# A change to a kernel

A Trainium2 kernel in raw Bass. Each change is traced through the code before it is run; then its result is given, and at the end why.

## The inputs

From the reference program:

~~~python
D_MODEL = 1024
BATCH = 1
SEQ = 128
DEPTH = 1
DEC_BATCH = 1
DEC_SEQ = 512
PAST_LEN = 256
GRID_W = 64
ATT_WIDTH = D_MODEL // 2
CONV_WIDTH = D_MODEL - ATT_WIDTH
HEAD_DIM = 64
N_ATT_HEADS = ATT_WIDTH // HEAD_DIM
CONV_K = 3
WIN_ROWS_MAX = 8
WIN_COLS = 16
COL_BLOCK = 16
KEY_SPAN = COL_BLOCK + WIN_COLS
N_COL_BLOCKS = GRID_W // COL_BLOCK
CTX_Q_BLOCK = 128
N_GROUPS = 4
EXPERTS_PER_GROUP = 4
N_EXPERTS = N_GROUPS * EXPERTS_PER_GROUP
TOP_K = 2
D_EXPERT = D_MODEL // 4
ALPHA = (2 * DEPTH) ** 0.25
BETA = (8 * DEPTH) ** -0.25
LN_EPS = 1e-5
NEG_INF = -1e30
kernel_name = "hybrid_natten_shortconv_hmoe_diffusion_step"
_drawn_inputs = setup_inputs
def setup_inputs(seed: int = 0) -> dict:
    key = jax.random.key(seed)
    ks = jax.random.split(key, 22)
    D = D_MODEL
    mix = ATT_WIDTH + CONV_WIDTH
    def nrm(k, shape, s):
        return s * jax.random.normal(k, shape, jnp.float32)
    return {
        "x_prompt": nrm(ks[0], (BATCH, SEQ, D), 1.0),
        "x_sample": nrm(ks[1], (DEC_BATCH, DEC_SEQ, D), 1.0),
        "cache_k": nrm(ks[2], (DEC_BATCH, DEPTH, N_ATT_HEADS, PAST_LEN, HEAD_DIM), 1.0),
        "cache_v": nrm(ks[3], (DEC_BATCH, DEPTH, N_ATT_HEADS, PAST_LEN, HEAD_DIM), 1.0),
        "c": nrm(ks[4], (DEC_BATCH, D), 1.0),
        "c_ctx": nrm(ks[5], (D,), 1.0),
        "w_ada": nrm(ks[6], (DEPTH, D, 6 * D), 0.5 * D ** -0.5),
        "b_ada": nrm(ks[7], (DEPTH, 6 * D), 0.02),
        "w_in": nrm(ks[8], (DEPTH, D, 3 * ATT_WIDTH + 3 * CONV_WIDTH), D ** -0.5),
        "conv_w": nrm(ks[9], (DEPTH, CONV_K, CONV_WIDTH), CONV_K ** -0.5),
        "rpb": nrm(ks[10], (DEPTH, N_ATT_HEADS, 2 * WIN_ROWS_MAX - 1, 2 * WIN_COLS - 1), 0.1),
        "w_out": nrm(ks[11], (DEPTH, mix, D), BETA * mix ** -0.5),
        "ln1_g": 1.0 + nrm(ks[12], (DEPTH, D), 0.02),
        "ln1_b": nrm(ks[13], (DEPTH, D), 0.02),
        "w_router_group": nrm(ks[14], (DEPTH, D, N_GROUPS), D ** -0.5),
        "b_router_group": nrm(ks[15], (DEPTH, N_GROUPS), 0.01),
        "w_router_expert": nrm(ks[16], (DEPTH, D, N_EXPERTS), D ** -0.5),
        "b_router_expert": nrm(ks[17], (DEPTH, N_EXPERTS), 0.01),
        "w_expert_in": nrm(ks[18], (DEPTH, N_EXPERTS, D, 2 * D_EXPERT), D ** -0.5),
        "w_expert_out": nrm(ks[19], (DEPTH, N_EXPERTS, D_EXPERT, D), BETA * D_EXPERT ** -0.5),
        "ln2_g": 1.0 + nrm(ks[20], (DEPTH, D), 0.02),
        "ln2_b": nrm(ks[21], (DEPTH, D), 0.02),
    }
def setup_inputs(seed=0):
    import zlib
    import numpy as np
    out = dict(_drawn_inputs(seed))
    spreads = {}
    factors = {'cache_k': 8.0,
     'cache_v': 6.845,
     'rpb': 64.0,
     'ln1_g': 2.789,
     'b_router_group': 159.06,
     'b_router_expert': 45.259,
     'ln2_g': 25.804,
     'ln2_b': 23.994,
     'ln1_b': 3.844}
    for name, (base, spread) in spreads.items():
        noise = np.random.default_rng([zlib.crc32(name.encode()), seed]).standard_normal(out[name].shape)
        drawn = base * np.exp(spread * noise) if base else spread * noise
        out[name] = __import__('jax').numpy.asarray(drawn.astype(out[name].dtype))
    for name, factor in factors.items():
        out[name] = (out[name] * factor).astype(out[name].dtype)
    return out
~~~

## The kernel

This version passes the check below. Parts that the changes do not touch are left out, as marked.

~~~python
import concourse.bass as bass
from concourse import mybir
from contextlib import ExitStack
def build(nc, ins, outs):
    fp32 = mybir.dt.float32
    fp32r = mybir.dt.float32r
    bf16 = mybir.dt.bfloat16
    i32 = mybir.dt.int32
    ALU = mybir.AluOpType
    ACT = mybir.ActivationFunctionType
    AX = mybir.AxisListType
    NS = ins["x_sample"].shape[1]
# ... lines 13 to 15 left out
    P = 128
    KD = D // P
    NT = TOK // P
    TS = NS // P
# ... lines 20 to 50 left out
    C_ID, C_TRI, C_MASK = 0, P, 2 * P
# ... lines 52 to 60 left out
    C_END = C_SEL + 2
    ctx = ExitStack()
    with ctx:
# ... lines 64 to 74 left out
        const = sb("const", [P, C_END])
# ... lines 76 to 86 left out
        PS = ctx.enter_context(nc.psum_tensor("PS", [P, 8, 512], fp32))
        ones = rows
        ident = const[:, C_ID:C_ID + P]
        back = const[:, C_BACK:C_BACK + P]
        tri = const[:, C_TRI:C_TRI + P]
        sel = const[:, C_SEL:C_SEL + 2]
        mask3 = const[:, C_MASK:C_MASK + 3 * SPAN].rearrange("p (a k) -> p a k", a=3)
# ... lines 94 to 105 left out
        x_nat = g1[:, :].rearrange("p (t d) -> p t d", t=NT)
        qT = g1[:, 0:HP * TOK].rearrange("p (m t) -> p m t", m=HP)
        kT = g1[:, HP * TOK:2 * HP * TOK].rearrange("p (m t) -> p m t", m=HP)
        x1 = x_nat
        x_strip = [x_nat[:, :, k * P:(k + 1) * P] for k in range(KD // 2)]
# ... lines 111 to 153 left out
        before = uni[:, 7984:7984 + 2 * NE].rearrange("p (b e) -> p b e", b=2)
        both = uni[:, 8016:8016 + 2 * NE].rearrange("p (b e) -> p b e", b=2)
# ... lines 156 to 223 left out
        s_xt = sem("x_transposed")
# ... lines 225 to 227 left out
        s_hp = sem("h_modulated_prompt")
# ... lines 229 to 353 left out
        def acc_read(eng, i):
            if i < 4:
                eng.wait_ge(s_acc_a, i + 1)
            elif i < 12:
                eng.wait_ge(s_acc_d, i - 3)
            else:
                eng.wait_ge(s_acc_a, i - 7)
        def w_used(eng, i):
            eng.wait_ge(s_acc, SUM0[i + 1])
        def overflow_chunks(eng):
            eng.wait_ge(s_over, 1)
            return eng.value_load(over_i[0:1, 0:1], min_val=0, max_val=MORE)
        def ada_bank(a):
            return (5, 6, 7, 4)[a]
        def sum_banks(i):
            return ((5, 6), (0, 1), (2, 3), (4, 7))[i] if i < 4 else (2 * (i % 2), 2 * (i % 2) + 1)
        T_ORDER = [NT - 1] + list(range(NT - 1))
        H2 = NT + 1
        def cond_of(t):
            return 1 if t == NT - 1 else 0
        OUT_BANK = [2 * ((n + 1) % 2) for n in range(NT)]
        def out_rows(t):
            return outs["y_prompt"][0] if t == NT - 1 else outs["y_sample"][0][t * P:(t + 1) * P, :]
        @block.sync
        def _(sp):
            sp.wait_ge(s_rpz, 1)
            sp.dma_start(rows[96:104, :], ins["c"][0].rearrange("(k c) -> k c", c=P)).then_inc(s_small, 16)
            sp.dma_start(rows[104:112, :], ins["c_ctx"].rearrange("(k c) -> k c", c=P)).then_inc(s_small, 16)
            sp.dma_start(rows[0:48, :], ins["b_ada"][0].rearrange("(s c) -> s c", c=P)).then_inc(s_small, 16)
            sp.dma_start(rows[64:76, :], ins["conv_w"][0].rearrange("k (m c) -> (k m) c", c=P)).then_inc(s_small, 16)
            def load_chunk(c, halves=(0, 1)):
                b, old = SLOT[c], LAST[c]
                for h in halves:
                    if old is not None and old[0] == "w":
                        sp.wait_ge(s_wlo, 2 * old[1] + h + 1)
                    elif old is not None and old[1] < NEAR:
                        sp.wait_ge(s_ada, 2 * old[1] + h + 1)
                    elif old is not None:
                        sp.wait_ge(s_adl, 2 * KD * (old[1] - NEAR) + KD * (h + 1))
                    sp.dma_start(raw_slot(b)[:, 4 * h:4 * h + 4, :], chunk_src(*c)[:, 4 * h:4 * h + 4, :]).then_inc(s_raw[b][h], 16)
            def mod_vector(dst, v, j):
                sp.dma_start(dst.rearrange("p (s c) -> p s c", s=KD),
                             dap(mod_dram, (v * KD * 2 + j) * P, [[0, P], [2 * P, KD], [1, P]])).then_inc(s_vec[j], 16)
            def load_third(a, h):
                sp.dma_start(raw_3[:, 4 * h:4 * h + 4, :], chunk_src("a", a)[:, 4 * h:4 * h + 4, :]).then_inc(s_raw3[h], 16)
            def load_x(h):
# ... lines 400 to 410 stand in the diff
                sp.wait_ge(s_ada, 3 + h)
                load_third(3, h)
            load_chunk(("w", 0), (1,))
            for c in STREAM[3:]:
                load_chunk(c)
            sp.wait_ge(s_wlo, 2 * (NW - 1))
            for b in range(2):
                sp.wait_ge(s_vout[b], 16 * (TS // 2))
            for n, step in ((0, 3), (1, 1)):
                for j in range(2):
                    for r in range(4):
                        src = dap(v_dram, ((4 * j + r) * GRID + KEY0[n]) * AW,
                                  [[AW, SPAN], [(KEY0[n + step] - KEY0[n]) * AW, 2], [1, AW]])
                        sp.dma_start(vblk[SPAN * r:SPAN * r + SPAN, 2 * n + j:2 * (n + step) + j + 1:2 * step, :],
                                     src).then_inc(s_vb, 16)
            sp.wait_ge(s_wlo, E0)
            sp.wait_ge(s_clo, 4)
            sp.wait_ge(s_mrd, 16)
            mod_vector(gate_a[1], 0, 1)
            mod_vector(lin_a[1], 2, 1)
            sp.dma_start(ln1_g, dap(ins["ln1_g"], 0, [[0, P], [1, D]])).then_inc(s_vec[1], 16)
            sp.dma_start(ln1_b, dap(ins["ln1_b"], 0, [[0, P], [1, D]])).then_inc(s_vec[1], 16)
            mod_vector(gate_a[0], 0, 0)
            mod_vector(lin_a[0], 2, 0)
            sp.wait_ge(s_yz, 32)
            sp.wait_ge(s_o, NV)
            sp.wait_ge(s_kps, 1)
            sp.dma_start(x1[:, NT - 1, :], ins["x_prompt"][0]).then_inc(s_xr[1], 16)
            mod_vector(lin_b[1], 1, 1)
            mod_vector(lin_b[0], 1, 0)
            sp.dma_start(x1[:, 0:TS, :], ins["x_sample"][0].rearrange("(t p) d -> p t d", p=P)).then_inc(s_xr[0], 16)
            def expert_in(e, h):
                slot = e % 2
                if h == 0 or e < 2:
                    sp.wait_ge(s_wlo, e + E0 - 1)
                else:
                    sp.wait_ge(s_wlp, e - 1)
                if e == 1:
                    sp.wait_ge(s_h2, 1 if h == 0 else H2)
                src = we_in[e].rearrange("(k p) n -> p k n" if e == 0 else "(p k) n -> p k n", p=P)
                sp.dma_start(raw_slot(slot)[:, 4 * h:4 * h + 4, :], src[:, 4 * h:4 * h + 4, :]).then_inc(s_raw[slot][h], 16)
            def expert_out(e):
                slot = e % 2
                if e < 2:
                    sp.wait_ge(s_h2, H2)
                    sp.wait_ge(s_h2t, NT)
# ... lines 457 to 504 left out
        def _(pool):
# ... lines 506 to 607 left out
                    nc.gpsimd.memset(small[:, 102:103], 0.0).then_inc(s_gi, 1)
            pool.wait_ge(s_pre, 16 * (NT - 1))
            for n, t in enumerate(T_ORDER[:-1]):
                pool.wait_ge(s_fin, n + 1)
                pool.dma_start(out_rows(t), fin_y[:, n, 1, :], accum_op=ALU.add).then_inc(s_done, 16)
        @block.scalar
        def _(act):
            act.dma_start(const[:, :], ins["const"]).then_inc(s_const, 16)
            act.wait_ge(s_small, 64)
            nc.scalar.activation(silu_t[96:112, :], rows[96:112, :], ACT.Exp, scale=-1.0).then_inc(s_silu, 1)
            def split_hi(i, halves=(0, 1)):
                if halves[0] == 0 and i >= 2:
                    w_used(act, i - 2)
                for h in halves:
                    raw_full(act, ("w", i), h)
                    half = slice(h * 4 * CH, (h + 1) * 4 * CH)
                    nc.scalar.activation(w_hi[:, i % 2, half], raw[:, SLOT["w", i], half], ACT.Copy).then_inc(s_whi, 1)
            def mod_copy(a):
                act.wait_ge(s_ada, 2 * a + 2)
                if a >= 2:
                    act.wait_ge(s_at0, a - 1)
                nc.scalar.activation(mod_row[:, a % 2, :], PS[:, ada_bank(a), :], ACT.Copy).then_inc(s_ar, 1)
            def modulate(k):
                act.wait_ge(s_mod, 1 + k // 4)
                if k >= 2:
                    act.wait_ge(s_hhi, k - 1)
                    act.wait_ge(s_hlo, k - 1)
                if k < 4:
                    act.wait_ge(s_xt, k + 1)
                    x_s, x_p = PS[:, k, :].rearrange("p (t c) -> p t c", t=TS), PS[:, 4, k * P:(k + 1) * P]
                else:
                    act.wait_ge(s_xc, k - 2)
                    x_s, x_p = x_strip[k - 4][:, 0:TS, :], x_strip[k - 4][:, TS, :]
                nc.scalar.activation(h_tmp[:, k % 2, 0:NS].rearrange("p (t c) -> p t c", t=TS), x_s, ACT.Identity,
                                     bias=modc[:, k, 0:1], scale=modc[:, 8 + k, 0:1]).then_inc(s_h, 1)
                nc.scalar.activation(h_tmp[:, k % 2, NS:TOK], x_p, ACT.Identity,
                                     bias=modc[:, k, 1:2], scale=modc[:, 8 + k, 1:2]).then_inc(s_hp, 1)
            def keep_x(g):
                act.wait_ge(s_xt, 5 + g)
                if g == 0:
                    nc.scalar.activation(x_nat[:, TS, 0:CH], PS[:, 7, :], ACT.Copy).then_inc(s_xc, 1)
                else:
                    nc.scalar.activation(x_strip[g - 1][:, 0:TS, :], PS[:, 3 - g % 2, :].rearrange("p (t c) -> p t c", t=TS),
                                         ACT.Copy).then_inc(s_xc, 1)
            split_hi(0, (0,))
            mod_copy(0)
# ... lines 654 to 668 stand in the diff
                               ap=[[NT * D, P], [-CB, r1 - r0], [P, NB], [-1, CB]])
            def evac(i):
                act.wait_ge(s_acc, i + 1)
                w = max(j for j in range(6) if SUM0[j] <= i)
                m = i - SUM0[w]
                b, b1 = sum_banks(i)
                if w == 0:
                    nc.scalar.activation(conv_y[:, m, 1:1 + HALF], PS[:, b, 0:HALF], ACT.Copy)
                    nc.scalar.activation(conv_y[:, m, 1 + HALF:1 + NS], PS[:, b1, 0:NS - HALF], ACT.Copy)
                    nc.scalar.activation(conv_y[:, m, 2 + NS:2 + TOK], PS[:, b1, NS - HALF:HALF], ACT.Copy).then_inc(s_acc_a, 1)
                elif w == 4:
                    r0 = HALF // GRID
                    nc.scalar.activation(q_back(m, 0, r0), PS[:, b, 0:HALF].rearrange("p (r n c) -> p r n c", n=NB, c=CB),
                                         ACT.Copy, scale=DH ** -0.5)
                    nc.scalar.activation(q_back(m, r0, ROWS), PS[:, b + 1, 0:NS - HALF].rearrange("p (r n c) -> p r n c", n=NB, c=CB),
                                         ACT.Copy, scale=DH ** -0.5)
                    nc.scalar.activation(qT[:, m, NS:TOK], PS[:, b + 1, NS - HALF:HALF], ACT.Copy,
                                         scale=DH ** -0.5).then_inc(s_acc_a, 1)
                elif w == 5:
                    nc.scalar.activation(kT[:, m, 0:HALF], PS[:, b, 0:HALF], ACT.Copy)
                    nc.scalar.activation(kT[:, m, HALF:TOK], PS[:, b + 1, 0:HALF], ACT.Copy).then_inc(s_acc_a, 1)
                else:
                    t = m
                    if t >= 2:
                        act.wait_ge(s_vout[t % 2], 16 * (t // 2))
                    else:
                        act.wait_ge(s_bd, 16)
                    nc.scalar.activation(stage[:, t % 2, :], PS[:, b, :], ACT.Copy).then_inc(s_acc_a, 1)
                    act.wait_ge(s_acc_a, i - 7)
                    if t < TS:
                        act.dma_start(v_dram[t * P:(t + 1) * P, :], stage[:, t % 2, :]).then_inc(s_vout[t % 2], 16)
                    else:
                        act.dma_start(outs["new_v"][0, 0].rearrange("h s d -> s h d"),
                                      stage[:, t % 2, :].rearrange("p (h d) -> p h d", h=HEADS)).then_inc(s_cache, 16)
            for w in range(6):
                first, end = SUM0[w], SUM0[w + 1]
                for m in range(end - first):
                    if w not in (1, 2):
                        evac(first + m)
                    if w == 5 and m == 0:
                        act.wait_ge(s_at0, NA)
                        nc.scalar.activation(late_row, PS[:, 6, 0:256], ACT.Copy).then_inc(s_ar, 1)
                    if w == 5 and m == 2:
                        act.wait_ge(s_mrow, 1)
                        nc.scalar.activation(cols[0:64, :], PS[0:64, 7, 0:P], ACT.Copy).then_inc(s_mrs, 1)
# ... lines 714 to 953 left out
        def _(dve):
# ... lines 955 to 960 left out
            link(V.memset(cond[:, :, :], 0.0))
            dve.wait_ge(s_silu, 1)
            link(V.tensor_scalar(silu_t[96:112, :], silu_t[96:112, :], 1.0, None, ALU.add))
            link(V.reciprocal(silu_t[96:112, :], silu_t[96:112, :]))
            V.tensor_tensor(rows[96:112, :], rows[96:112, :], silu_t[96:112, :], ALU.mult).then_inc(s_silu, 1)
            dve.wait_ge(s_rows, 1)
            V.tensor_copy(cols[:, :], PS[:, 7, 0:P]).then_inc(s_silu, 1)
            dve.wait_ge(s_silu, 3)
            V.tensor_copy(cond[:, :, 0:2], cols[:, 96:96 + 2 * KD].rearrange("p (j k) -> p k j", j=2)).then_inc(s_silu, 1)
            link(V.tensor_scalar(cols[:, 8:16], cols[:, 8:16], 1.0, None, ALU.add))
            def split_lo(i, halves=(0, 1)):
                for h in halves:
                    half = slice(h * 4 * CH, (h + 1) * 4 * CH)
                    dve.wait_ge(s_whi, 2 * i + h + 1)
                    V.tensor_tensor(w_lo[:, i % 2, half], raw[:, SLOT["w", i], half], w_hi[:, i % 2, half].bitcast(fp32),
                                    ALU.subtract).then_inc(s_wlo, 1)
            def mod_columns(u):
                dve.wait_ge(s_at0, 2 * u + 2)
                src = PS[:, 7, 0:32].rearrange("p (v u s j) -> p v u s j", v=2, u=2, s=4)
                dst = modc[:, 0:16, :].rearrange("p (v u s) j -> p v u s j", v=2, u=2)
                bias = cols[:, 0:16].rearrange("p (v u s) -> p v u s", v=2, u=2)
                V.tensor_tensor(dst[:, :, u], src[:, :, u], bias[:, :, u].unsqueeze(3).to_broadcast([P, 2, 4, 2]),
                                ALU.add).then_inc(s_mod, 1)
            def round_h(k):
                dve.wait_ge(s_h, k + 1)
                dve.wait_ge(s_hp, k + 1)
                V.tensor_copy(h_hi[:, k, :], h_tmp[:, k % 2, :]).then_inc(s_hhi, 1)
                dve.wait_ge(s_hhi, k + 1)
                V.tensor_tensor(h_lo[:, k, :], h_tmp[:, k % 2, :], h_hi[:, k, :].bitcast(fp32), ALU.subtract).then_inc(s_hlo, 1)
            def late_ada(a, h):
                b = a % 2
                dve.wait_ge(s_raw[1][h], 16 * NTH["a", a])
                if h == 0 and a >= NEAR + 2:
                    dve.wait_ge(s_at0, a - 1)
                for k in range(4 * h, 4 * h + 4):
                    for j in range(2):
                        acc, w = ada_sum[b][:, j, :], raw_slot(1)[:, k, :]
                        if k == 0:
                            V.tensor_scalar(acc, w, cond[:, k, j:j + 1], None, ALU.mult).then_inc(s_adl, 1)
                        else:
                            dve.wait_ge(s_adl, 2 * KD * (a - NEAR) + 2 * k + j - 1)
                            V.scalar_tensor_tensor(out=acc, in0=w, scalar=cond[:, k, j:j + 1], in1=acc,
                                                   op0=ALU.mult, op1=ALU.add).then_inc(s_adl, 1)
            split_lo(0, (0,))
            mod_columns(0)
# ... lines 1006 to 1014 stand in the diff
            dve.wait_ge(s_silu, 4)
            for h in range(2):
                late_ada(4, h)
            dve.wait_ge(s_const, 16)
            dve.wait_ge(s_bt, 16 * 3 * HEADS)
            for a in range(3):
                m = V.tensor_tensor(bias_t[:, a, :, :], bias_t[:, a, :, :],
                                    mask3[:, a, :].unsqueeze(1).to_broadcast([P, DR, SPAN]), ALU.add)
            m.then_inc(s_bm, 1)
            split_lo(2)
            AT_CONV_IN = [(5, 0), (5, 1), (6, 0), (6, 1)]
            for m in range(4):
                dve.wait_ge(s_acc_a, m + 1)
                dve.wait_ge(s_acc, 5 + m)
                b = 2 * (m % 2)
                V.tensor_tensor(conv_y[:, m, 1:1 + HALF], PS[:, b, 0:HALF], conv_y[:, m, 1:1 + HALF], ALU.mult)
                V.tensor_tensor(conv_y[:, m, 1 + HALF:1 + NS], PS[:, b + 1, 0:NS - HALF], conv_y[:, m, 1 + HALF:1 + NS], ALU.mult)
                V.tensor_tensor(conv_y[:, m, 2 + NS:2 + TOK], PS[:, b + 1, NS - HALF:HALF],
                                conv_y[:, m, 2 + NS:2 + TOK], ALU.mult).then_inc(s_acc_d, 1)
                late_ada(*AT_CONV_IN[m])
            dve.wait_ge(s_acc_d, 4)
            for m in range(4):
                link(V.tensor_scalar(conv_o[:, m, 1:2 + TOK], conv_y[:, m, 0:1 + TOK], cols[:, 64 + m:65 + m], None, ALU.mult))
                for tap in (1, 2):
                    link(V.scalar_tensor_tensor(out=conv_o[:, m, 1:2 + TOK], in0=conv_y[:, m, tap:tap + 1 + TOK],
                                                scalar=cols[:, 64 + 4 * tap + m:65 + 4 * tap + m], in1=conv_o[:, m, 1:2 + TOK],
                                                op0=ALU.mult, op1=ALU.add))
                if m == 0:
                    split_lo(3)
                dve.wait_ge(s_acc, 9 + m)
                b = 2 * (m % 2)
                V.tensor_tensor(conv_o[:, m, 1:1 + HALF], PS[:, b, 0:HALF], conv_o[:, m, 1:1 + HALF], ALU.mult)
                V.tensor_tensor(conv_o[:, m, 1 + HALF:1 + NS], PS[:, b + 1, 0:NS - HALF], conv_o[:, m, 1 + HALF:1 + NS], ALU.mult)
                V.tensor_tensor(conv_o[:, m, 2 + NS:2 + TOK], PS[:, b + 1, NS - HALF:HALF],
                                conv_o[:, m, 2 + NS:2 + TOK], ALU.mult).then_inc(s_acc_d, 1)
                if m >= 2:
                    late_ada(7, m - 2)
            split_lo(4)
            for a in (8, 9):
                for h in range(2):
                    late_ada(a, h)
            split_lo(5)
            for a in (10, 11):
                for h in range(2):
                    late_ada(a, h)
# ... lines 1060 to 1151 left out
            def choose(n):
# ... lines 1153 to 1160 left out
                link(V.tensor_scalar(e_open, const[:, C_GROUP:C_GROUP + NE], g_num, -3.0e38, ALU.not_equal, ALU.mult))
# ... lines 1162 to 1165 left out
                link(V.tensor_tensor(OH[:, n], const[:, C_NUM:C_NUM + NE].unsqueeze(1).to_broadcast([P, 2, NE]),
# ... lines 1167 to 1175 left out
                V.tensor_scalar(chunk_tok[:, n % 2], OH[:, n], const[:, C_TOK + n:C_TOK + n + 1], None, ALU.mult)
            def put(n):
# ... lines 1178 to 1183 left out
                V.tensor_tensor(slot_hot[:, n % 2], const[:, C_COL:C_COL + P].unsqueeze(1).to_broadcast([P, 2, P]),
# ... lines 1185 to 1306 left out
            def chunk_count():
                dve.wait_ge(s_xn, NT - 1)
                above = rt[:, 520:520 + NE * (NT - 1)].rearrange("p (e j) -> p e j", e=NE)
                link(V.tensor_tensor(above, cnt.unsqueeze(2).to_broadcast([P, NE, NT - 1]),
                                     const[:, C_CH + 1:C_CH + NT].unsqueeze(1).to_broadcast([P, NE, NT - 1]), ALU.is_gt))
# ... lines 1312 to 1323 left out
            def chunk_bases():
# ... lines 1325 to 1333 left out
                link_over(V.tensor_tensor(base, base, const[:, C_OVER:C_OVER + NE], ALU.add))
# ... lines 1335 to 1351 left out
            def overflow_hots():
                slots, over_at = rs[:, 100:100 + 2 * NT], rs[:, 110:110 + 2 * NT]
                NC1 = NE + MORE
                link_over(V.tensor_tensor(chunk_ge, slot_f.unsqueeze(2).to_broadcast([P, 2 * NT, NC1]),
                                     const[:, C_CH + 1:C_CH + 1 + NC1].unsqueeze(1).to_broadcast([P, 2 * NT, NC1]), ALU.is_ge))
# ... lines 1357 to 1360 left out
                link_over(V.tensor_tensor(over_4, over_4,
                                     const[:, C_TOK:C_TOK + NT].unsqueeze(2).unsqueeze(3).to_broadcast([P, NT, 2, MORE]), ALU.mult))
                V.tensor_tensor(over_hot, const[:, C_COL:C_COL + P].unsqueeze(1).to_broadcast([P, 2 * NT, P]),
                                over_at.unsqueeze(2).to_broadcast([P, 2 * NT, P]), ALU.is_equal).then_inc(s_hot, 1)
            def overflow_table():
                over_f = rs[:, 121:121 + MORE]
                le = rt[:, 360:360 + MORE * NE].rearrange("p (i e) -> p i e", i=MORE)
                link_over(V.tensor_tensor(le, ends.unsqueeze(1).to_broadcast([P, MORE, NE]),
                                          const[:, C_IOTA:C_IOTA + MORE].unsqueeze(2).to_broadcast([P, MORE, NE]), ALU.is_le))
# ... lines 1370 to 1422 left out
            def last_tile():
                n = NT - 1
                b = (NT + n) % 2
                u, z = fin_y[:, n, 0, :], fin_y[:, n, 1, :]
                V.scalar_tensor_tensor(out=z, in0=x1[:, T_ORDER[n], :], scalar=ALPHA, in1=u, op0=ALU.mult, op1=ALU.add).then_inc(s_fz, 1)
                dve.wait_ge(s_fz, NT)
                link(V.scalar_tensor_tensor(out=u, in0=z, scalar=neg_mean[:, n:n + 1], in1=fin_v[:, 2, :], op0=ALU.add, op1=ALU.mult))
                inverse(NT + n)
                for h in range(2):
                    c = slice(h * CH, (h + 1) * CH)
                    V.scalar_tensor_tensor(out=u[:, c], in0=u[:, c], scalar=rstd[:, b:b + 1], in1=fin_v[:, 3, c], op0=ALU.mult,
                                           op1=ALU.add).then_inc(s_finl, 1)
            V.tensor_scalar(alpha_id, ident, ALPHA, None, ALU.mult).then_inc(s_aid, 1)
            dve.wait_ge(s_x1g, 16)
            dve.wait_ge(s_xn, NT)
            for t in T_ORDER:
                V.tensor_tensor(x1[:, t, :], x1[:, t, :], x1_gain, ALU.mult).then_inc(s_xg, 1)
            dve.wait_ge(s_x1b, 16)
            dve.wait_ge(s_xg, NT)
            for n, t in enumerate(T_ORDER):
                if n == 1:
                    dve.wait_ge(s_gi, 2)
                V.tensor_tensor_reduce(out=x1[:, t, :], in0=x1[:, t, :], in1=x1_shift, scale=1.0, scalar=0.0, op0=ALU.add,
                                       op1=ALU.add, accum_out=x1_sum[:, n:n + 1]).then_inc(s_x1, 1)
            dve.wait_ge(s_x1, NT)
            link(V.tensor_scalar(x1_sum, x1_sum, -ALPHA / D, None, ALU.mult))
            dve.wait_ge(s_fv, 64)
            add_rows(0)
            for n in range(NT + 1):
                if n < NT:
                    gate_rows(n)
                    mean(n)
                if n + 1 < NT:
                    add_rows(n + 1)
                if 1 <= n < NT:
                    inverse(NT + n - 1)
                    centred(n - 1)
            last_tile()
        @block.tensor
        def _(pe):
            T = nc.tensor
            def three(out, lh, ll, rh, rl, first, last):
                T.matmul(out, lh, rh, start=first, stop=False)
                T.matmul(out, lh, rl, start=False, stop=False)
                return T.matmul(out, ll, rh, start=False, stop=last)
# ... lines 1468 to 1478 stand in the diff
                        raw_full(pe, ("a", a), h)
                    for g in range(4):
                        k = 4 * h + g
# ... lines 1482 to 1487 stand in the diff
                    s = 4 * ADA_COL[a] + j
                    out = PS[:, 7, 2 * s:2 * s + 2]
                    m = T.matmul(out, mod_row[:, a % 2, j * P:(j + 1) * P], sel, start=True, stop=True)
                m.then_inc(s_at0, 1)
            def reduce_late(a):
                q = a - NEAR
                pe.wait_ge(s_rpz, 8)
                pe.wait_ge(s_adl, 2 * KD * (q + 1))
                for j in range(2):
                    for h in range(2):
                        g = 2 * j + h
                        m = T.matmul(PS[32 * g:32 * g + 32, 6, 0:256], one_col[:, 31 - q:63 - q],
                                     ada_sum[a % 2][:, j, 256 * h:256 * h + 256], start=(a == NEAR), stop=(a == NA - 1))
                m.then_inc(s_at0, 1)
            def turn_late():
                pe.wait_ge(s_ar, NEAR + 1)
                for c in range(2):
                    m = T.transpose(PS[:, 7, c * P:(c + 1) * P], late_row[:, c * P:(c + 1) * P], ident)
                m.then_inc(s_at0, 1)
            def turn_x(k):
                for t in range(TS):
                    T.transpose(PS[:, k, t * P:(t + 1) * P], x_nat[:, t, k * P:(k + 1) * P], ident)
                T.transpose(PS[:, 4, k * P:(k + 1) * P], x_nat[:, TS, k * P:(k + 1) * P], ident).then_inc(s_xt, 1)
            def turn_group(g):
                if g == 0:
                    pe.wait_ge(s_x[1], 32)
                    pe.wait_ge(s_mod, 1)
                elif g >= 3:
                    pe.wait_ge(s_xc, g - 1)
                for j in range(4):
                    if g == 0:
                        m = T.transpose(PS[:, 7, j * P:(j + 1) * P], x_nat[:, TS, (4 + j) * P:(5 + j) * P], ident)
                    else:
                        m = T.transpose(PS[:, 3 - g % 2, j * P:(j + 1) * P], x_nat[:, j, (3 + g) * P:(4 + g) * P], ident)
                m.then_inc(s_xt, 1)
            def project(w, m, ks=range(KD)):
                wh, wl = w_slot(w_hi, w), w_slot(w_lo, w)
                i = SUM0[w] + m
                if i >= 4:
                    acc_read(pe, i - 2)
                for k in ks:
                    if m == 0 and k % 4 == 0:
                        pe.wait_ge(s_wlo, 2 * w + k // 4 + 1)
                    if w == 0 and m == 0:
                        pe.wait_ge(s_hlo, k + 1)
                        if k == 0:
                            pe.wait_ge(s_ar, 2)
                    f, l = k == 0, k == KD - 1
                    a, b = wh[:, k, m * P:(m + 1) * P], wl[:, k, m * P:(m + 1) * P]
                    for h in range(2):
                        out = PS[:, sum_banks(i)[h], 0:HALF]
                        sl = slice(h * HALF, (h + 1) * HALF)
                        T.matmul(out, a, h_hi[:, k, sl], start=f, stop=False)
                        T.matmul(out, a, h_lo[:, k, sl], start=False, stop=False)
                    for h in range(2):
                        out = PS[:, sum_banks(i)[h], 0:HALF]
                        sl = slice(h * HALF, (h + 1) * HALF)
                        mm = T.matmul(out, b, h_hi[:, k, sl], start=False, stop=l)
# ... lines 1546 to 1571 stand in the diff
            project(0, 3, range(4))
            def project_v(t):
                wh, wl = w_slot(w_hi, 3), w_slot(w_lo, 3)
                i = SUM0[3] + t
                acc_read(pe, i - 2)
                ts = slice(t * P, (t + 1) * P)
                for k in range(KD):
                    if t == 0 and k % 4 == 0:
                        pe.wait_ge(s_wlo, 6 + k // 4 + 1)
                    mm = three(PS[:, 2 * (i % 2), :], h_hi[:, k, ts], h_lo[:, k, ts], wh[:, k, :], wl[:, k, :], k == 0, k == KD - 1)
                mm.then_inc(s_acc, 1)
            REDUCE_AT = {(1, 0): 4, (2, 0): 5, (2, 2): 6, (3, 1): 7, (3, 3): 8, (4, 0): 9, (4, 2): 10, (5, 0): 11}
            for w in range(6):
                for m in range(NT if w == 3 else 4):
                    if w == 3:
                        project_v(m)
                    else:
                        project(w, m, range(4, KD) if w == 0 else range(KD))
                    if (w, m) in REDUCE_AT:
                        reduce_late(REDUCE_AT[w, m])
                    if w == 5 and m == 1:
                        turn_late()
                    if w == 5 and m == 2:
                        pe.wait_ge(s_mod, 3)
                        T.transpose(PS[0:64, 7, 0:P], modc[:, 16:48, :].rearrange("p s j -> p (s j)"), ident).then_inc(s_mrow, 1)
                if w == 4:
                    pe.wait_ge(s_ck, 32)
                    for m in range(HP):
                        for j in range(2):
                            mm = T.transpose(PS[:, 4 + m // 2, (2 * (m % 2) + j) * P:(2 * (m % 2) + j + 1) * P],
                                             ck_nat[:, j, m * P:(m + 1) * P], ident)
                    mm.then_inc(s_ckt, 1)
            def scores(v):
                if v >= 2:
                    pe.wait_ge(s_p, 2 * (v - 2) + 2)
                bank = 2 * (v % 2)
                if v < PAIRS:
                    g, n = v // NB, v % NB
                    for r in (0, DH):
                        q = qT[r:r + DH, g, n * P:(n + 1) * P]
                        keys = kT[r:r + DH, g, 0:NS].rearrange("p (w c) -> p w c", c=GRID)[:, :, KEY0[n]:KEY0[n] + SPAN]
                        T.matmul(PS[:, bank + r // DH, 0:LOC], q, keys, start=True, stop=True)
                    for r in (0, DH):
                        q = qT[r:r + DH, g, n * P:(n + 1) * P]
                        mm = T.matmul(PS[:, bank + r // DH, LOC:LOC + PAST], q, ck_T[r:r + DH, g, :], start=True, stop=True)
                else:
                    for j in range(4):
                        for r in (0, DH):
                            mm = T.matmul(PS[:, bank + r // DH, j * P:(j + 1) * P], qT[r:r + DH, j, NS:TOK], kT[r:r + DH, j, NS:TOK],
                                          start=True, stop=True)
                mm.then_inc(s_s, 1)
            def turn(v):
                if v >= 1:
                    pe.wait_ge(s_pts, v)
                for side in range(2):
                    pe.wait_ge(s_pn, 2 * v + side + 1)
                    for j in range(4):
                        mm = T.transpose(PS[:, 4 + side, j * P:(j + 1) * P], prob[:, 2 * (v % 2) + side, j * P:(j + 1) * P],
                                         back if v < PAIRS else ident)
                mm.then_inc(s_pt, 1)
            def values(v):
# ... lines 1633 to 1635 left out
                if v < PAIRS:
# ... lines 1637 to 1639 left out
                    for j in range(4):
                        for side in range(2):
                            h, r = 2 * g + side, side * DH
                            vals = vblk[:, 2 * n + j, h * DH:(h + 1) * DH] if j < 2 else ctx_v[:, j - 2, h * DH:(h + 1) * DH]
                            mm = T.matmul(PS[r:r + DH, 6 + g % 2, n * P:(n + 1) * P], vals, prob_T[v % 2][side][:, j * P:(j + 1) * P],
                                          start=(j == 0), stop=(j == 3))
                else:
                    pe.wait_ge(s_mlo, HP - 1)
                    for j in range(4):
                        for side in range(2):
                            h, r = 2 * j + side, side * DH
                            mm = T.matmul(PS[r:r + DH, 6, j * P:(j + 1) * P], stage[:, 0, h * DH:(h + 1) * DH],
# ... lines 1652 to 1663 left out
            for v in range(NV + 2):
                if v < NV:
                    scores(v)
                if v == 0:
                    for m in range(HP):
                        mm = T.transpose(PS[:, 6, m * P:(m + 1) * P], kT[:, m, NS:TOK], ident)
# ... lines 1670 to 1700 left out
            def turn_h2(n):
                if n >= 1:
                    pe.wait_ge(s_h2c, 2 * n)
                for h in range(2):
                    if n == NT - 1 or h == 0:
                        pe.wait_ge(s_h2, n + 1 + h)
                    for k in range(4 * h, 4 * h + 4):
                        mm = T.transpose(PS[:, 4 + h, (k % 4) * P:(k % 4 + 1) * P], h2_held[n][:, k, :], ident)
                    if n == NT - 1 or h == 1:
                        mm.then_inc(s_h2t, 1)
            def router(n):
# ... lines 1712 to 1714 left out
                for k in range(KD):
                    if k % 4 == 0:
                        pe.wait_ge(s_h2c, 2 * n + 1 + k // 4)
                    mm = T.matmul(PS[:, 2 if n == NT - 1 else 6, 0:NR], h2_T[:, k, :], wr[:, k, :], start=(k == 0), stop=(k == KD - 1))
                mm.then_inc(s_lg, 1)
            def gather_first(n):
                pe.wait_ge(s_o0, n + 1)
                if n == 0:
                    pe.wait_ge(s_mor, NT - 1)
                    pe.wait_ge(s_zero, 1)
                    for h in range(2):
                        T.matmul(PS[:, h, :], zeros.bitcast(bf16)[:, 0:P], zeros.bitcast(bf16)[:, 0:1].to_broadcast([P, CH]),
                                 start=True, stop=False)
                for k in range(KD):
                    mm = T.matmul(PS[:, k // 4, (k % 4) * P:(k % 4 + 1) * P], h2_held[n][:, k, :], hot_0[:, n, :],
# ... lines 1730 to 1732 left out
            def rank(n):
                pe.wait_ge(s_one, n + 1)
                out = PS[:, 3 if n == NT - 1 else 6, 32:32 + NE]
                T.matmul(out, tri, both[:, n % 2, :], start=True, stop=False)
                T.matmul(out, ones[:, :], before[:, n % 2, :], start=False, stop=True).then_inc(s_pos, 1)
            def fill(n):
                pe.wait_ge(s_plr, n + 1)
                for c in range(2):
                    mm = T.matmul(PS[:, 7, 0:NE], slot_hot[:, n % 2, c, :], chunk_tok[:, n % 2, c, :],
# ... lines 1742 to 1766 left out
            T.matmul(PS[:, 6, 64:64 + NE], ones[:, :], before[:, NT % 2, :], start=True, stop=True).then_inc(s_cnt, 1)
            def turn_rows(c, b, over=False):
# ... lines 1769 to 1776 left out
                for k in range(KD):
                    mm = T.transpose(PS[:, 2 + k // 4, (k % 4) * P:(k % 4 + 1) * P], hg[:, b, k::KD], ident)
# ... lines 1779 to 1809 left out
            def turn_act(c, b):
# ... lines 1811 to 1813 left out
                for k in range(2):
                    mm = T.transpose(PS[:, 4, k * P:(k + 1) * P], sil[:, 2, k::2], ident)
                mm.then_inc(s_at, 1)
            def overflow_list():
                pe.wait_ge(s_hot, 1)
                for i in range(2 * NT):
                    mm = T.matmul(PS[:, 5, 0:MORE], over_hot[:, i, :], over_tok[:, i, :], start=(i == 0), stop=(i == 2 * NT - 1))
# ... lines 1821 to 1848 left out
            def residual(n):
# ... lines 1850 to 1852 left out
                for h in range(2):
                    T.matmul(PS[:, 2 * (n % 4) + h, :], alpha_id, x1[:, T_ORDER[n], h * CH:(h + 1) * CH], start=True, stop=False)
            def gated(n):
                pe.wait_ge(s_fm, n + 1)
                for h in range(2):
                    mm = T.matmul(PS[:, 2 * (n % 4) + h, :], ident, fin_y[:, n, 0, h * CH:(h + 1) * CH], start=False, stop=True)
# ... lines 1859 to 1864 left out
def constants():
    import numpy as np
    P, NE, CAP, NT, MORE, SPAN, CB, NS = 128, 16, 128, 5, 10, 32, 16, 8
    ident = np.eye(P, dtype=np.float32)
# ... lines 1869 to 1882 left out
    return np.concatenate([ident, tri, *masks, np.tile(row, (P, 1)), tok.astype(np.float32),
                           np.tile(iota, (P, 1)).astype(np.float32), ident[::-1],
# ... lines 1885 to 1891 left out
def kernel(**inputs):
# ... lines 1893 to 1901 left out
    for name in _INS + ["const"]:
# ... lines 1903 to 1908 left out
    return tuple(r.results[0][f"out_{name}"] for name, _ in _OUTS)
~~~

## The check

Each version is built for the chip and then run in the instruction-level simulator with its race detector on. The run must end, and the outputs must be finite and agree with the reference within bounds. A version can fail by a data race, a semaphore race, a deadlock, NaN or inf, wrong values, a read of memory that it has not written, or a refusal by the build. The simulator fills memory that was never written with NaN and refuses most reads of bytes that still belong to an earlier tile. The race detector takes semaphore waits and drains, with what follows from them, as order. Queue order serves between TensorE's matmuls and transposes, except in the row-tile case below; on another engine it does not order a compute instruction's write after an earlier compute instruction's read, whatever the distance. It also counts as data races, when nothing orders them, two engines on one PSUM bank and 32-partition quadrant, reads included; two matmuls from different row tiles of one tiling mode into one bank and quadrant; and two Pool instructions in which different Q7 cores both read or both write the same 16 partitions, the cores being counted from each operand's start partition. A wait on an engine's compute instruction covers its earlier compute instructions. Most reads of SBUF or PSUM bytes last written under another tensor's name are refused, padding included.

## Change 1, to the kernel above

~~~diff
--- before.py
+++ after.py
@@ -400,11 +400,11 @@
                 c = slice(h * CH, (h + 1) * CH)
                 sp.dma_start(x_nat[:, 0:TS, c], ins["x_sample"][0][:, c].rearrange("(t p) d -> p t d", p=P)).then_inc(s_x[h], 16)
                 sp.dma_start(x_nat[:, TS, c], ins["x_prompt"][0][:, c]).then_inc(s_x[h], 16)
-            load_x(0)
             load_chunk(("w", 0), (0,))
             load_chunk(("a", 0))
             for h in range(2):
                 load_third(1, h)
+            load_x(0)
             load_x(1)
             load_chunk(("a", 2))
             for h in range(2):
@@ -654,15 +654,18 @@
             mod_copy(1)
             for k in range(4):
                 modulate(k)
-            for g in range(3):
-                keep_x(g)
+            keep_x(0)
             mod_copy(2)
+            keep_x(1)
+            keep_x(2)
             mod_copy(3)
             keep_x(3)
             keep_x(4)
-            for k in range(4, KD):
-                modulate(k)
+            modulate(4)
+            modulate(5)
             split_hi(0, (1,))
+            modulate(6)
+            modulate(7)
             split_hi(1)
             def q_back(m, r0, r1):
                 return bass.AP(tensor=g1, offset=m * TOK + P - 1 - CB * r0,
@@ -1006,9 +1009,11 @@
             for k in range(4):
                 round_h(k)
             mod_columns(1)
-            for k in range(4, KD):
-                round_h(k)
+            round_h(4)
+            round_h(5)
             split_lo(0, (1,))
+            round_h(6)
+            round_h(7)
             split_lo(1)
             for at in (0, NS + 1, TOK + 2):
                 link(V.memset(conv_y[:, :, at:at + 1], 0.0))
@@ -1468,11 +1473,11 @@
             pe.wait_ge(s_const, 16)
             pe.wait_ge(s_silu, 2)
             T.transpose(PS[:, 7, 0:P], rows[:, :], ident).then_inc(s_rows, 1)
-            def ada(a):
+            def ada(a, halves=(0, 1)):
                 src = raw_3 if a % 2 else raw_slot(SLOT["a", a])
                 if a == 2:
                     pe.wait_ge(s_xc, 1)
-                for h in range(2):
+                for h in halves:
                     if a % 2:
                         pe.wait_ge(s_raw3[h], 16 * (a // 2 + 1))
                     else:
@@ -1482,6 +1487,9 @@
                         m = T.matmul(PS[32 * g:32 * g + 32, ada_bank(a), :], cond[:, k, :], src[:, k, :],
                                      start=(h == 0), stop=(h == 1))
                     m.then_inc(s_ada, 1)
+            def busy(n):
+                for _ in range(n):
+                    T.matmul(PS[:, 3, P:512], ident, const[:, 0:512 - P], start=True, stop=True)
             def fold(a):
                 pe.wait_ge(s_ar, a + 1)
                 for j in range(4):
@@ -1546,26 +1554,36 @@
                 if l:
                     mm.then_inc(s_acc, 1)
             pe.wait_ge(s_silu, 4)
+            busy(8)
+            ada(0, (0,))
+            busy(2)
+            ada(0, (1,))
+            busy(2)
+            ada(1, (0,))
+            fold(0)
+            busy(1)
+            ada(1, (1,))
+            busy(1)
+            fold(1)
+            busy(1)
             pe.wait_ge(s_x[0], 32)
             for k in range(4):
                 turn_x(k)
-            ada(0)
-            ada(1)
-            fold(0)
-            fold(1)
             project(0, 0, range(1))
             turn_group(0)
-            project(0, 0, range(1, 4))
+            project(0, 0, range(1, 2))
+            project(0, 1, range(2))
+            project(0, 0, range(2, 4))
+            project(0, 1, range(2, 4))
             ada(2)
             turn_group(1)
             turn_group(2)
-            ada(3)
+            ada(3, (0,))
             fold(2)
-            project(0, 1, range(2))
+            ada(3, (1,))
+            turn_group(3)
             fold(3)
-            turn_group(3)
             turn_group(4)
-            project(0, 1, range(2, 4))
             pe.wait_ge(s_xc, 5)
             project(0, 2, range(4))
             pe.wait_ge(s_mod, 2)
~~~

### Trace

1. The diff, hunk by hunk.
 - SP: `load_x(0)` moves behind the first half of `("w", 0)`, `("a", 0)` and both halves of third 1. Touches `x_nat`, `s_x[0]`.
 - ACT: `mod_copy(2)` moves between `keep_x(0)` and `keep_x(1)`; `split_hi(0, (1,))` moves between `modulate(5)` and `modulate(6)`. Touches `s_ar`, `s_xc`, `s_whi`, banks 7, 2, 3.
 - DVE: `split_lo(0, (1,))` moves between `round_h(5)` and `round_h(6)`.
 - PE: `ada` gains `halves`; the new `busy(n)` writes `PS[:, 3, 128:512]`.
 - PE order: `ada(0)`, `ada(1)`, `fold(0)`, `fold(1)` move ahead of `turn_x(0..3)`; `project(0, 1, ...)` moves ahead of `ada(2)`; `ada(3)` is split around `fold(2)`.

2. Could the SP order starve PE? `ada(0)` needs `("a", 0)` and `s_silu` 4, and `ada(1)` needs third 1; all of these are now issued before `load_x(0)`. `load_third(3, h)` waits `s_ada` at 3+h, which `ada(1)` raises (3 and 4) without needing x. The slot table `LAST` is left out; if `("a", 2)` reuses the slot of `("a", 0)`, its wait is `s_ada` 1 and 2, raised by `ada(0)`. No cycle arises here.

3. `busy`: are its operands legal, and are they written? `ident` and `const[:, 0:384]` are fp32 in SBUF, loaded under `pe.wait_ge(s_const, 16)`. The output is 384 fp32 columns inside bank 3. No other engine has touched bank 3 at that point, and the next writer is `turn_x(3)` on the same engine. The Trainium skill says matmuls start and complete in program order, so these two writes are ordered. The values are overwritten before any read.

4. Does splitting `ada` break an accumulation? `start=(h == 0)` clears the bank's bits on one quadrant. Between the halves of `ada(1)` (bank 6) come `fold(0)` in bank 7 and `busy` in bank 3. Between the halves of `ada(0)` (bank 5) comes `busy`. Between the halves of `ada(3)` (bank 4) comes `fold(2)` in bank 7. Nothing clears the bits of the open group.

5. The early folds. `fold(0)` waits `s_ar` 1, from `mod_copy(0)` after `s_ada` 2; `fold(1)` waits `s_ar` 2, from `mod_copy(1)` after `s_ada` 4. Their output is bank 7, where the DVE copy of the turned `rows` ended before `s_silu` 4, on which PE waited. After them `s_at0` is 2, so DVE can run `mod_columns(0)`, which waits `s_at0` 2 and raises `s_mod` to 1. Previously these folds came after all of `turn_x`; now they come before it.

6. What hung on the old order? `modulate(k)` opens with `act.wait_ge(s_mod, 1 + k // 4)`, and for k below 4 with `act.wait_ge(s_xt, k + 1)`. It then reads `PS[:, k, :]` and `PS[:, 4, k * P:(k + 1) * P]`. `turn_x(k)` writes four transposes into bank k and a fifth into `PS[:, 4, k * P:(k + 1) * P]`, and increments `s_xt` on that fifth.
 All four turns share bank 4. In the old order `s_mod` 1 needed `fold(1)`, which PE issued after `turn_x(3)`, so no `modulate` could begin before bank 4 was complete.

7. Does any line in the new order keep ACT out of bank 4 until `turn_x(3)` ends? By hand:
 - `s_mod` reaches 1 without any x, following step 5; only DVE's small add separates it from `fold(1)`.
 - PE waits `s_x[0]` 32 once, then runs `turn_x(0)`; `s_xt` becomes 1.
 - ACT, having done `mod_copy(1)`, passes both waits of `modulate(0)`. It reads bank 0, then bank 4 columns 0:128 over 128 partitions.
 - PE goes straight on to `turn_x(1)`: four transposes into bank 1, then one into bank 4 columns 128:256. The loop holds no wait.
 - `turn_x(2)` and `turn_x(3)` write bank 4 columns 256:384 and 384:512 in the same way.
 `modulate(0)` is ordered only behind `turn_x(0)`. Nothing orders its bank 4 read against the bank 4 writes of `turn_x(1..3)`, in either direction. The first PE wait on ACT's progress is `s_hlo` 1 in `project(0, 0, range(1))`, after the loop. The columns differ, but the bank and all four quadrants are the same.

8. Do disjoint columns help? The Trainium skill states that PSUM must be guarded by bank and quadrant, and that a TensorE write against a ScalarE read raises a collision even at disjoint columns of the bank. The check counts this as a data race. The reads of banks 0 to 3 themselves are clean: bank k is complete at `s_xt` k+1. The middle trip, `modulate(1)` (`s_xt` 2), meets `turn_x(2)` and `turn_x(3)` in bank 4; `modulate(3)` (`s_xt` 4) is the only one ordered after all four.

9. `project(0, 1, range(2))` in banks 0 and 1: are `modulate(0)` and `modulate(1)` finished with them? `project(0, 0, range(1, 2))` waits `s_hlo` 2, which follows both modulates through `round_h(1)`. Closed.

10. `ada(2)` in bank 7 waits `s_xc` 1, after `keep_x(0)` read it. `turn_group(1)` and `turn_group(2)` in banks 2 and 3 follow `s_hlo` 4 from `project(0, 0, range(2, 4))`, so the reads of those banks are done. `ada(3)` in bank 4 follows the same wait.

11. Deadlock in the new ACT order? `mod_copy(2)` needs `s_ada` 6 and `s_at0` 1; PE reaches `ada(2)` after `keep_x(0)`, which precedes it. `fold(2)` needs `s_ar` 3, and `mod_copy(2)` supplies it. `mod_copy(3)` needs `keep_x(1)` and `keep_x(2)` (`s_xt` 6 and 7), both turned already, and `s_ada` 8. `turn_group(3)` needs `s_xc` 2 and `turn_group(4)` needs `s_xc` 3. `split_hi(0, (1,))` needs the second half of `("w", 0)`, issued after `s_ada` 4. The DVE order mirrors the ACT order. No cycle.

12. Weighing. Data values and progress hold on the printed lines. The one fault found is the lost order between `modulate(0..2)` reading bank 4 on ACT and the later `turn_x` writes to bank 4 on PE. It follows from the wait structure on every schedule, so a detector working from semaphore order should report it early. The forecast is a data race, as a PSUM bank conflict in bank 4.

Verdict before the run: it fails with a data race (chance of passing: 4 in 100).

### Result

The version failed with a data race.

~~~text
PsumBankConflict: PSUM bank conflict (core 0): Activation READ(PS) and the earlier PE WRITE(PS) both use PSUM bank 4, partitions 0-31, and nothing orders them: the earlier instruction is PE instruction #60 and engine Activation is only synchronized with PE instructions through #45.
Prior Instruction I-2964 :  PE Matmult out=[dt.float32@PS_set+2432:[[4096, 128], [1, 128]]] in=[dt.float32@const_set:[[700, 128], [1, 128]], dt.float32@g1_set+4480:[[5120, 128], [1, 128]]] start_tensor_calc=True stop_tensor_calc=True is_transpose=True tile_size=(128, 128) tile_position=(0, 0)  update:S[x_transposed]++1
Current Instruction I-613 : ACT Activation out=[dt.float32@uni_set+7212:[[11600, 128], [1, 128]]] in=[dt.float32@PS_set+2048:[[4096, 128], [1, 128]], dt.float32@modc_set+1:[[96, 128], [1, 1]], dt.float32@modc_set+17:[[96, 128], [1, 1]], 0] func=ActivationFunctionType.Identity  update:S[h_modulated_prompt]++1
~~~

## Trying a fix

Step 7 found it. PE instruction #60 writes from PS_set+2432, bank 4 column 384: it is the fifth transpose of `turn_x(3)`. #45, fifteen earlier, is the last of `turn_x(0)`. ACT's I-613, reading at 2048, is the prompt activation of `modulate(0)`.

~~~diff
--- before.py
+++ after.py
@@ -634,5 +634,5 @@
                     act.wait_ge(s_hlo, k - 1)
                 if k < 4:
-                    act.wait_ge(s_xt, k + 1)
+                    act.wait_ge(s_xt, 4)
                     x_s, x_p = PS[:, k, :].rearrange("p (t c) -> p t c", t=TS), PS[:, 4, k * P:(k + 1) * P]
                 else:
~~~

`s_xt` reaches 4 only at the last transpose of `turn_x(3)`, so all four prompt reads follow every bank 4 turn. The turn loop waits on nothing from ACT, so the wait adds no cycle. The next bank 4 writer, `ada(3, (0,))`, follows `s_hlo` 4 and thus these reads. The early folds and moved ACT copies recount cleanly; what remains is a hidden fault resting on left-out buffer placements. Chance of passing: 92 in 100.

The patched version passed the check.

The pass confirms that bank 4's reads in `modulate(0..3)` now follow its turns; the patched version was not run on a chip. The wait cures the fault but adds more order than needed. It also holds back the read of bank `k`, for which `s_xt` at `k + 1` was enough, so that read can no longer overlap later turns. By the printed waits, `s_xt` at `k + 1` before the first activation and a wait for 4 between the two would keep that overlap only for bank 0's read in `modulate(0)`, since that wait for 4 also holds back `modulate(1..3)` behind it on ACT; that form was not run. The early folds stay.

## Why change 1 failed

The rule is in the check's text and the Trainium skill: a PE write and a ScalarE read on one bank and quadrant collide even at disjoint columns. Before the change, `act.wait_ge(s_mod, 1 + k // 4)` protected bank 4, through `mod_columns(0)` and the folds issued behind all the turns. On a chip an actual overlap raises an error and can return wrong data; no chip run shows whether these accesses overlap in time.

The trace in hindsight. The forecast of a data race was right, and for the real cause. Step 7 decided it, with step 6 naming the protection that was lost.

One side statement in step 7 is false: "The first PE wait on ACT's progress is `s_hlo` 1". After the turns, `project` first waits `s_wlo` 1, which depends on ACT's `split_hi(0, (0,))`; `s_hlo` 1 is the first that depends on `modulate(0)`. The finding does not change.

Step 2 left the slot table conditional, since those lines are not printed. The patched version keeps the change's other moves, and with them it passed the simulator's check, the slot reuse that step 2 left open included.

To carry over. When a change moves the producer of one semaphore ahead of other work, list what consumers of that semaphore were implicitly ordered behind, and check PSUM by whole bank and quadrant, above all where one bank is filled over several increments.
